# A change to a kernel

A Trainium2 kernel in raw Bass. Each change is traced through the code before it is run; then its result is given, and at the end why.

## The inputs

From the reference program:

~~~python
D_MODEL = 2048
BATCH = 1
SEQ = 256
DEPTH = 1
N_META = 16
RWKV_HEAD = 64
RWKV_HEADS = D_MODEL // RWKV_HEAD
RWKV_DIM = RWKV_HEADS * RWKV_HEAD
DECAY_LORA = 96
ICL_LORA = 96
GATE_LORA = 256
DECAY_SCALE = math.exp(-0.5)
GN_EPS = 64e-5
POOL_WINDOWS = (2, 4, 8, 16)
POOL_GROUPS = len(POOL_WINDOWS)
POOL_DIM = D_MODEL // 2
POOL_GROUP_DIM = POOL_DIM // POOL_GROUPS
N_BRANCHES = 2
RWKV_SPLITS = (RWKV_DIM, RWKV_DIM, RWKV_DIM, DECAY_LORA, ICL_LORA, GATE_LORA)
RWKV_COLS = sum(RWKV_SPLITS)
IN_COLS = RWKV_COLS + POOL_DIM + N_BRANCHES * D_MODEL
PEER_HEADS = 8
PEER_TOPK = 16
N_KEYS = 128
N_EXPERTS = N_KEYS * N_KEYS
PEER_KEY_DIM = 256
PEER_HALF = PEER_KEY_DIM // 2
PEER_BLOCK = 128
DN_ALPHA = (2.0 * DEPTH) ** 0.25
DN_BETA = (8.0 * DEPTH) ** -0.25
LN_EPS = 1e-5
kernel_name = 'hybrid_rwkv7_pool_peer_deepnorm'
_drawn_inputs = setup_inputs
def setup_inputs(seed: int = 0) -> dict:
    key = jax.random.key(seed)
    ks = iter(jax.random.split(key, 40))
    nrm = lambda shape, scale: jax.random.normal(next(ks), shape, jnp.float32) * scale
    uni = lambda shape, lo, hi: jax.random.uniform(next(ks), shape, jnp.float32, lo, hi)
    L, D = DEPTH, D_MODEL
    return {
        'x': nrm((BATCH, SEQ, D), 1.0),
        'meta_tokens': nrm((N_META, D), 1.0),
        'ln_in_g': 1.0 + nrm((D,), 0.05),
        'ln_in_b': nrm((D,), 0.05),
        'w_in': nrm((L, D, IN_COLS), D ** -0.5),
        'mu_shift': uni((L, RWKV_COLS), 0.0, 1.0),
        'w0': uni((L, RWKV_DIM), -4.0, 2.0),
        'w_w2': nrm((L, DECAY_LORA, RWKV_DIM), DECAY_LORA ** -0.5),
        'a0': nrm((L, RWKV_DIM), 0.5),
        'w_a2': nrm((L, ICL_LORA, RWKV_DIM), ICL_LORA ** -0.5),
        'w_g2': nrm((L, GATE_LORA, RWKV_DIM), GATE_LORA ** -0.5),
        'k_k': 0.85 + nrm((L, RWKV_DIM), 0.05),
        'k_a': 1.0 + nrm((L, RWKV_DIM), 0.05),
        'r_k': nrm((L, RWKV_HEADS, RWKV_HEAD), 0.1),
        'gn_g': 1.0 + nrm((L, RWKV_DIM), 0.05),
        'gn_b': nrm((L, RWKV_DIM), 0.05),
        'w_pool': nrm((L, POOL_GROUPS, POOL_GROUP_DIM, POOL_GROUP_DIM), POOL_GROUP_DIM ** -0.5),
        'pool_scale': 1.0 + nrm((L, POOL_DIM), 0.1),
        'b_gate': nrm((L, N_BRANCHES, D), 0.1),
        'w_branch_a': nrm((L, RWKV_DIM, D), RWKV_DIM ** -0.5),
        'w_branch_b': nrm((L, POOL_DIM, D), POOL_DIM ** -0.5),
        'w_out': nrm((L, D, D), DN_BETA * D ** -0.5),
        'ln1_g': 1.0 + nrm((L, D), 0.05),
        'ln1_b': nrm((L, D), 0.05),
        'w_q_peer': nrm((L, D, PEER_HEADS * PEER_KEY_DIM), D ** -0.5),
        'sub_keys': nrm((L, 2, N_KEYS, PEER_HALF), PEER_HALF ** -0.5),
        'u_table': nrm((L, N_EXPERTS, D), D ** -0.5),
        'v_table': nrm((L, N_EXPERTS, D), DN_BETA),
        'ln2_g': 1.0 + nrm((L, D), 0.05),
        'ln2_b': nrm((L, D), 0.05),
    }
def setup_inputs(seed=0):
    import zlib
    import numpy as np
    out = dict(_drawn_inputs(seed))
    spreads = {}
    factors = {}
    for name, (base, spread) in spreads.items():
        noise = np.random.default_rng([zlib.crc32(name.encode()), seed]).standard_normal(out[name].shape)
        drawn = base * np.exp(spread * noise) if base else spread * noise
        out[name] = __import__('jax').numpy.asarray(drawn.astype(out[name].dtype))
    for name, factor in factors.items():
        out[name] = (out[name] * factor).astype(out[name].dtype)
    return out
~~~

## The kernel

This version passes the check below. Parts that the changes do not touch are left out, as marked.

~~~python
import concourse.bass as bass
from concourse import mybir
from contextlib import ExitStack
import numpy as np
F32 = mybir.dt.float32
I32 = mybir.dt.int32
U32 = mybir.dt.uint32
F32R = mybir.dt.float32r
ALU = mybir.AluOpType
ACT = mybir.ActivationFunctionType
AX = mybir.AxisListType
P = 128
D = 2048
KT = D // P
META = 16
SEQ = 256
T = META + SEQ
TT = SEQ // P
HEAD = 64
PAIRS = D // P
CH = 64
NCH = 5
TP = NCH * CH
PAD = TP - T
# ... lines 25 to 74 left out
class Core:
# ... lines 76 to 93 left out
    def open_weights(self, w, ctx):
# ... lines 95 to 99 left out
        self.halves = [(W, h, i * D + b * P) for b in range(PAIRS) for i in range(3) for h in range(2)]
        self.halves += [(W, h, POOL0 + j * P) for j in range(POOL_DIM // P) for h in range(2)]
        self.merge_at = len(self.halves)
# ... lines 103 to 105 left out
    def open_routing(self):
# ... lines 107 to 123 left out
        self.ef, self.ex = self.over("expert_sides", [P, 2, TOPK], small + 640), self.over("expert_f", [P, TOPK], small + 768)
# ... lines 125 to 164 left out
    def round_half(self, act, g):
        wait(act, self.s_used, g - 2)
        act.wait_ge(self.s_raw[g % 3], 16 * (g // 3) + 16)
        self.nc.scalar.copy(self.w_high[g % 3][:].bitcast(F32R), self.w_raw[g % 3][:]).then_inc(self.s_rounded, 1)
    def rest_half(self, dve, g):
        dve.wait_ge(self.s_rounded, g + 1)
        rest_bits(self.nc.vector, self.w_rest[g % 3][:], self.w_raw[g % 3][:], self.w_high[g % 3][:]).then_inc(self.s_split, 1)
def wait(eng, sem, value):
    if not isinstance(value, int) or value > 0:
        eng.wait_ge(sem, value)
# ... lines 175 to 178 left out
def split(nc, high, low, x):
# ... lines 180 to 187 left out
def front_stage(k, w):
    nc = k.nc
    with ExitStack() as ctx:
# ... lines 191 to 205 left out
        pp = [k.ps(f"lora_project{i}", [P, T], ctx) for i in range(4)]
# ... lines 207 to 258 left out
        def _(pe):
# ... lines 260 to 317 left out
            for kt in range(KT):
# ... lines 319 to 321 left out
                mm = product(nc, k.project[0][:, 0:T], (k.w_high[g][:, kh, :], k.w_rest[g][:, kh, :]),
# ... lines 323 to 326 left out
        def _(act):
# ... lines 328 to 377 left out
            for g in range(3):
                k.round_half(act, g)
# ... lines 380 to 398 left out
        def _(dve):
# ... lines 400 to 411 left out
                d()
                v.reciprocal(rs[0:n, i, 0:1], rs[0:n, i, 0:1]).then_inc(s_var, 1)
            def first_var():
                dve.wait_ge(s_squares, 1)
                v.tensor_scalar(squares, squares, 1.0 / D, LN_EPS, ALU.mult, ALU.add)
                d()
                v.reciprocal(rs[:, 1, 0:1], squares).then_inc(s_first_var, 1)
            def centre(i, own):
                x, n = tiles[i]
                x = x[:, own]
                dve.wait_ge(s_rstd, i // 2 + 1)
                v.tensor_scalar(x, x, mv[0:n, i, 0:1], rs[0:n, i, 1:2], ALU.subtract, ALU.mult).then_inc(s_h, 1)
            def rounded(n):
                t, q = PIECES[n]
                own, at = slice(4 * q, 4 * q + 4), slice(META + t * P, META + (t + 1) * P)
                dve.wait_ge(s_ev, n + 1)
                v.tensor_copy(k.hT_high[:, own, at].bitcast(F32R), turned[t][:, own, :])
                d()
                rest_bits(v, k.hT[:, own, at], turned[t][:, own, :], k.hT_high[:, own, at]).then_inc(s_hT, 1)
            def rest_lora(g, own=slice(0, POOL0 - LORA0)):
                at = slice(QK * g, QK * g + QK)
                return rest_bits(v, lrest[:, at, own], lraw[:, at, own], lhigh[:, at, own])
            wide = lambda c: gb[:, c * KT:(c + 1) * KT].rearrange("p (k a) -> p k a", a=1).to_broadcast((P, KT, META))
            dve.wait_ge(s_meta, 16)
            measure(0)
            centre(0, slice(0, D))
            dve.wait_ge(s_x[1], 16)
            measure(2, first_var)
            dve.wait_ge(s_gb, 1)
            dve.wait_ge(s_turn, 1)
            v.tensor_tensor(meta_turned[:], tp[0][:, 0:KT * META].rearrange("p (k t) -> p k t", t=META), wide(0), ALU.mult).then_inc(s_meta_ev, 1)
            centre(2, slice(0, 512))
            centre(2, slice(512, D))
            d()
            v.tensor_tensor(meta_turned[:], meta_turned[:], wide(1), ALU.add)
            rounded(0)
            v.tensor_copy(k.hT_high[:, :, 0:META].bitcast(F32R), meta_turned[:])
            d()
            rest_bits(v, k.hT[:, :, 0:META], meta_turned[:], k.hT_high[:, :, 0:META]).then_inc(s_hT, 1)
            dve.wait_ge(s_wround, 1)
            rest_lora(0, FIRST).then_inc(s_wsplit, 1)
            rounded(1)
            dve.wait_ge(s_wround, 2)
            for own in OTHERS:
                ins = rest_lora(0, own)
            ins.then_inc(s_wsplit, 1)
            for g in range(1, 4):
                rounded(2 * g)
                rounded(2 * g + 1)
                dve.wait_ge(s_wround, g + 2)
                rest_lora(g).then_inc(s_wsplit, 1)
            dve.wait_ge(s_pv, 1)
            v.tensor_copy(k.vec[:, 0:8, :], pv[:, 0:P].rearrange("p (v r) -> p v r", r=16))
            v.tensor_copy(k.vec[:, 8:NRAW, :], pv[:, P:P + 64].rearrange("p (v r) -> p v r", r=16))
            v.tensor_copy(k.pool_scale[:], pv[:, P + 64:P + 72])
            v.tensor_scalar(k.om_lora[:], k.mu_lora[:], -1.0, 1.0, ALU.mult, ALU.add).then_inc(s_om, 1)
            d()
            v.tensor_scalar(k.vec[:, V_OMR:V_OMV + 1, :], k.vec[:, V_MUR:V_MUV + 1, :], -1.0, 1.0, ALU.mult, ALU.add)
            v.tensor_scalar(k.vec[:, V_W0H:V_A0H + 1, :], k.vec[:, V_W0:V_A0 + 1, :], 0.5, None, ALU.mult)
            v.tensor_scalar(k.vec[:, V_KAH, :], k.vec[:, V_KA, :], 0.5, None, ALU.mult)
            v.tensor_scalar(k.vec[:, V_KAC, :], k.vec[:, V_KA, :], -0.5, 1.0, ALU.mult, ALU.add)
            for g in range(3):
                k.rest_half(dve, g)
            def mix(n):
                i = ORDER4[n]
                c = k.lora_tiles[i][1]
                dve.wait_ge(s_own, n + 1)
                v.scalar_tensor_tensor(out=k.lora[0:c, i, 1:T], in0=pp[i][0:c, 0:T - 1], scalar=k.mu_lora[0:c, i:i + 1],
                                       in1=k.lora[0:c, i, 1:T], op0=ALU.mult, op1=ALU.add).then_inc(s_mix, 1)
            def residual(g, op, t):
                v.tensor_tensor(k.h[:, t, :], k.h[:, t, :], g, op)
            dve.wait_ge(s_wide, 32)
            dve.wait_ge(s_turn, 1 + 4 * TT)
            residual(gam, ALU.mult, 0)
            mix(0)
            residual(gam, ALU.mult, 1)
            mix(1)
            d()
            residual(bet, ALU.add, 0)
            mix(2)
# ... lines 492 to 498 stand in the diff
    ("u", 3, 3), ("T", 4, 2), ("s", 3, 3), ("r", 4, 3), ("bo", 0, 1), ("f", 11, 0),
    ("u", 4, 3), ("Z", 5, 2), ("gr", 0, 1), ("s", 4, 3), ("T", 5, 2), ("t", 0, 1), ("gr", 1, 1), ("r", 0, 2), ("rb", 0, 1),
# ... lines 501 to 515 stand in the diff
)
WINDOWS_AT = ((1, 0), (1, 2))
GATES = 4
CARRIED = (1, 2, 3)
STREAM = ("split", "f", "e")
def schedule(order, units):
    for b in range(-1, PAIRS + 5):
        for name, i, stage in order:
            p = b - stage
            if 0 <= p < (PAIRS + 5 if name in STREAM else PAIRS):
                units[name](i, p, p % 2)
def pool_window(nc, a, scratch, length):
    n, d = nc.vector, nc.vector.drain
    x, size, c0, at = a, 1, 0, 0
    d()
    while size < length:
        y = scratch[at]
        n.tensor_tensor(y[:, c0 + size:T], x[:, c0 + size:T], x[:, c0:T - size], ALU.add)
        d()
        x, c0, size, at = y, c0 + size, 2 * size, 1 - at
    return n.scalar_tensor_tensor(out=a[:, META:], in0=x[:, META:T], scalar=1.0 / length, in1=a[:, META:], op0=ALU.mult, op1=ALU.subtract)
def rwkv_stage(k, w):
    nc = k.nc
    with ExitStack() as ctx:
        sb = lambda name, shape: k.sb(name, shape, ctx=ctx)
        two = lambda name, shape: [sb(f"{name}{i}", shape) for i in range(2)]
        three = lambda name, shape: [sb(f"{name}{i}", shape) for i in range(3)]
        HK = KT // 2
        ww2, wa2, wg2 = sb("w_decay2", [DECAY_LORA, P]), sb("w_rate2", [ICL_LORA, P]), sb("w_gate2", [P, 2, P])
        eps = sb("group_norm_eps", [P, 1])
        r, kx, v = two("r", [P, TP]), two("k", [P, TP]), two("v", [P, TP])
        sg, am, cs, csm = sb("decay_sigmoid", [P, TP]), sb("rate", [P, TP]), sb("decay_sum", [P, TP]), sb("decay_sum_prev", [P, TP])
        pe_, pi, pm = sb("decay_prod", [P, TP]), sb("decay_prod_inv", [P, TP]), sb("decay_prod_prev", [P, TP])
        kn, sq, rn = sb("k_for_norm", [P, TP]), sb("k_square", [P, TP]), sb("k_rnorm", [P, TP])
        k2, t1, rk = sb("k_mixed", [P, TP]), sb("k_scale", [P, TP]), sb("r_k_prod", [P, TP])
        gate, bon = three("gate", [P, SEQ]), three("bonus", [P, SEQ])
        ast, rst = two("A_st", [P, NCH, CH]), three("R_st", [P, NCH, CH])
        bst, kst, vst = (sb(n, [P, NCH, CH]) for n in ("B_st", "K_st", "V_st"))
        ends = two("chunk_decay", [P, NCH])
        ltd, lto, zs = (sb(n, [P, NCH, CH]) for n in ("LT_diag", "LT_off", "Z_st"))
        xs, yz = sb("X_blocks", [P, NCH, HALF]), sb("Y_LX_blocks", [P, 2, NCH, HALF])
        yb, lx = yz[:, 0], yz[:, 1]
        mt, ys = two("MT_st", [P, NCH, CH]), two("Y_st", [P, NCH, CH])
        rbk, tok = two("RBKT_st", [P, 8, CH]), two("BKV_by_token", [P, 3 * NCH - 2, CH])
        rhs, u, spc, s = sb("rhs", [P, CH]), sb("U", [P, CH]), sb("S_decayed", [P, CH]), two("S", [P, CH])
        yc, ysq, rstd = sb("y", [P, SEQ]), sb("y_square", [P, SEQ]), sb("y_rstd", [P, SEQ])
        pr = k.project
        low = k.ps("low_rank", [P, 512], ctx)
        inv = [k.ps(f"invert{i}", [P, 512], ctx) for i in range(3)]
        ch = [k.ps(f"chain{i}", [P, 512], ctx) for i in range(2)]
        c3 = lambda t, n=CH: t.rearrange("p (c t) -> p c t", t=n)
        names = ("lora_w", "own", "shifted", "lora_mm", "sig", "csum", "exps",
                 "ksq", "norm", "nroot", "rk", "bonus", "bonr", "st", "kst", "vst", "endc", "gram",
                 "maskT", "off", "mtr", "gram2", "rbr", "tok_mm", "tok", "X", "Y", "Z", "Zst", "WT", "Yfull",
                 "rhs", "rhsc", "U", "Uc", "Snew", "S", "Yo", "Yc", "sqr", "var", "vsqrt",
                 "done", "zero", "rst", "y", "yhigh", "sg", "rate")
        q = {n: k.sem(f"r_{n}") for n in names}
        n_zero = 6
        ones = k.const[:, C_ONES:C_ONES + P]
        turn, center = k.const[:, C_IST:C_IST + CH], k.const[:, C_CEN:C_CEN + CH]
        upper, lower = k.const[:, C_BLK:C_BLK + 1], k.const[:, C_BLK + 1:C_BLK + 2]
        heads = (slice(0, HEAD), slice(HEAD, P))
        real = slice(PAD, TP)
        flat = lambda t: t[:].rearrange("p c t -> p (c t)")[:, real]
        rhs_ps, u_ps, var_ps = ch[0][:, 0:CH], ch[0][:, CH:2 * CH], ch[0][:, 256:512]
        s_ps, y_ps = inv[0][:, TP:TP + CH], ch[1][:, P:P + SEQ]
        def mask(c0, n):
            return k.const[:, c0:c0 + CH].rearrange("p (c t) -> p c t", c=1).to_broadcast((P, n, CH))
        def block_mask(c0, n):
            return k.const[:, c0:c0 + HALF].rearrange("p (c t) -> p c t", c=1).to_broadcast((P, n, HALF))
        def by_head(out, wts, x, start=True, stop=True):
            for h in heads:
                mm = nc.tensor.matmul(out[h], wts[h], x[h], start=start, stop=stop)
            return mm
        def by_token(par, n, c):
            return tok[par][:, n * (NCH - 1) + c, :]
        def chunks(i):
            return range(1 if (1 << i) >= META else 0, NCH)
        Wg = w["w_g2"][0].rearrange("(j p) c -> p j c", p=P)
        block = ctx.enter_context(nc.Block())
        @block.sync
        def _(sp):
            for b in range(PAIRS):
# ... lines 599 to 604 left out
            for g in range(PAIRS * 6, k.merge_at + GATES + 3):
# ... lines 606 to 612 left out
        def _(pe):
            at, lead = [KT], [KT]
            def f(n, b, par):
                for _ in range(n):
# ... lines 617 to 621 left out
                    if g == k.merge_at + GATES:
# ... lines 623 to 627 left out
                    t0 = META if g >= k.merge_at else 0
                    mm = product(nc, pr[tile % 2][:, 0:T - t0], (k.w_high[g % 3][:, kh, :], k.w_rest[g % 3][:, kh, :]),
                                 (k.hT_high[:, kt, t0:T], k.hT[:, kt, t0:T]), kt == 0, kt == KT - 1)
# ... lines 631 to 633 left out
            def lw(_, p, par):
# ... lines 635 to 637 left out
                nc.tensor.matmul(low[:, 0:T], ww2[:], k.lora[0:DECAY_LORA, 0, :], start=True, stop=True).then_inc(q["lora_mm"], 1)
            def la(_, p, par):
                wait(pe, q["sig"], p * 3 + 1)
                nc.tensor.matmul(low[:, 0:T], wa2[:], k.lora[0:ICL_LORA, 1, :], start=True, stop=True).then_inc(q["lora_mm"], 1)
            def lg(_, p, par):
                wait(pe, q["sig"], p * 3 + 2)
                for j in range(2):
                    mm = nc.tensor.matmul(low[:, 0:SEQ], wg2[:, j, :], k.lora[:, 2 + j, META:T], start=(j == 0), stop=(j == 1))
                mm.then_inc(q["lora_mm"], 1)
            def nm(_, p, par):
                wait(pe, q["sig"], p * 3 + 3)
                wait(pe, q["ksq"], p + 1)
                nc.tensor.matmul(low[:, 0:T], ones, sq[:, real], start=True, stop=True).then_inc(q["norm"], 1)
# ... lines 651 to 682 left out
            def Z(i, p, par):
# ... lines 684 to 693 left out
                mm.then_inc(q["Z"], 1)
# ... lines 695 to 717 left out
            def output(c, p, par):
# ... lines 719 to 723 left out
                by_head(y, u, rbk[par][:, c - 1, :], start=False).then_inc(q["Yo"], 1)
# ... lines 725 to 728 left out
            def s_(c, p, par):
                wait(pe, q["Uc"], p * 5 + c + 1)
                if c < NCH - 1:
                    if c == 0:
                        wait(pe, q["off"], min(p + 2, PAIRS))
# ... lines 734 to 737 left out
            def gv(_, p, par):
                wait(pe, q["sqr"], p + 1)
                if p + 1 < PAIRS:
                    wait(pe, q["Uc"], p * 5 + 6)
                nc.tensor.matmul(var_ps, ones, ysq[:], start=True, stop=True).then_inc(q["var"], 1)
            schedule(PE_ORDER, {"f": f, "lw": lw, "la": la, "lg": lg, "nm": nm, "bo": bo, "gr": gr, "rb": rb, "t": t,
                                "Z": Z, "T": T_, "r": r_, "u": u_, "s": s_, "gv": gv})
            f(3 * KT, PAIRS + 5, 0)
        @block.scalar
        def _(act):
            def sp_(u, b, par):
                if 3 <= b * 6 + u < k.merge_at + 2:
                    k.round_half(act, b * 6 + u)
            def e(i, p, par):
                if p >= PAIRS:
                    return
                o = (V_OMR, V_OMK, V_OMV)[i]
                t = (r, kx, v)[i][par]
                if i == 0:
                    wait(act, q["st"], p - 1)
                    wait(act, q["rst"], p - 1)
                wait(act, k.s_used, p * 6 + 2 * i + 2)
                nc.scalar.activation(t[:, real], pr[(3 * p + i) % 2][:, 0:T], ACT.Copy, scale=k.vec[:, o, p:p + 1]).then_inc(q["own"], 1)
            def kn_(_, p, par):
                wait(act, q["shifted"], p * 3 + 3)
                wait(act, q["st"], p)
                nc.scalar.activation(kn[:, real], kx[par][:, real], ACT.Copy, scale=k.vec[:, V_KK, p:p + 1])
            def sq_(_, p, par):
                wait(act, q["shifted"], p * 3 + 3)
                wait(act, q["norm"], p)
                nc.scalar.activation(sq[:, real], kx[par][:, real], ACT.Square, scale=k.vec[:, V_KK, p:p + 1]).then_inc(q["ksq"], 1)
            def lw(_, p, par):
                wait(act, q["csum"], p)
                wait(act, q["lora_mm"], p * 3 + 1)
                nc.scalar.activation(sg[:, real], low[:, 0:T], ACT.Tanh, scale=0.5, bias=k.vec[:, V_W0H, p:p + 1]).then_inc(q["sig"], 1)
                wait(act, q["sig"], p * 3 + 1)
                nc.scalar.activation(sg[:, real], sg[:, real], ACT.Copy, scale=0.5, bias=0.5).then_inc(q["sg"], 1)
            def la(_, p, par):
                wait(act, q["st"], p)
                wait(act, q["lora_mm"], p * 3 + 2)
                nc.scalar.activation(am[:, real], low[:, 0:T], ACT.Tanh, scale=0.5, bias=k.vec[:, V_A0H, p:p + 1]).then_inc(q["sig"], 1)
            def lg(_, p, par):
                wait(act, q["done"], p - 2)
                wait(act, q["lora_mm"], p * 3 + 3)
                nc.scalar.copy(gate[p % 3][:], low[:, 0:SEQ]).then_inc(q["sig"], 1)
            def lt(_, p, par):
                wait(act, q["rk"], p)
                wait(act, q["sig"], p * 3 + 2)
                nc.scalar.activation(t1[:, real], am[:, real], ACT.Identity, scale=k.vec[:, V_KAH, p:p + 1],
                                     bias=k.vec[:, V_KAC, p:p + 1]).then_inc(q["rate"], 1)
            def ex(_, p, par):
                wait(act, q["endc"], p)
                wait(act, q["rst"], p)
                wait(act, q["csum"], p + 1)
                nc.scalar.activation(pe_[:, real], cs[:, real], ACT.Exp, scale=-DECAY)
                nc.scalar.activation(pi[:, real], cs[:, real], ACT.Exp, scale=DECAY)
                nc.scalar.activation(pm[:, real], csm[:, real], ACT.Exp, scale=-DECAY).then_inc(q["exps"], 1)
            def nm(_, p, par):
                wait(act, q["st"], p)
                wait(act, q["norm"], p + 1)
                nc.scalar.activation(rn[:, real], low[:, 0:T], ACT.Sqrt).then_inc(q["nroot"], 1)
            def ab(_, p, par):
                wait(act, q["shifted"], p * 3 + 3)
                wait(act, q["tok"], p * 2)
                nc.scalar.copy(flat(vst), v[par][:, real]).then_inc(q["vst"], 1)
            def t(j, p, par):
                wait(act, q["tok_mm"], p * 2 + j + 1)
                n = min(8, 3 * NCH - 2 - 8 * j) * CH
                dst = tok[par][:].rearrange("p a b -> p (a b)")[:, 8 * j * CH:8 * j * CH + n]
                nc.scalar.copy(dst, low[:, 0:n]).then_inc(q["tok"], 1)
            def r_(c, p, par):
                wait(act, q["rhs"], p * 5 + c + 1)
                nc.scalar.copy(rhs[:], rhs_ps).then_inc(q["rhsc"], 1)
            def u_(c, p, par):
                wait(act, q["U"], p * 5 + c + 1)
                nc.scalar.copy(u[:], u_ps).then_inc(q["Uc"], 1)
            def y(_, p, par):
                wait(act, q["done"], p)
                wait(act, q["Yo"], p * 4 + 4)
                nc.scalar.activation(ysq[:], y_ps, ACT.Square).then_inc(q["sqr"], 1)
                nc.scalar.copy(yc[:], y_ps).then_inc(q["Yc"], 1)
            def lo(_, p, par):
                wait(act, q["Z"], p * 2)
                wait(act, q["maskT"], p + 1)
                nc.scalar.activation(lto[:], c3(inv[0][:, 0:TP]), ACT.Copy, scale=upper).then_inc(q["off"], 1)
            def yf(_, p, par):
                wait(act, q["Y"], p * LEVELS + LEVELS - 1)
                nc.scalar.activation(ys[par][:, :, 0:HALF], yb[:], ACT.Copy, scale=upper)
                nc.scalar.activation(ys[par][:, :, HALF:CH], yb[:], ACT.Copy, scale=lower).then_inc(q["Yfull"], 1)
            def gv(_, p, par):
                wait(act, q["done"], p)
                wait(act, q["var"], p + 1)
                nc.scalar.activation(rstd[:], var_ps, ACT.Sqrt, scale=1.0 / HEAD, bias=eps[:, 0:1]).then_inc(q["vsqrt"], 1)
                if p == PAIRS - 1:
                    k.round_half(act, k.merge_at + 2)
                    k.round_half(act, k.merge_at + 3)
            def ge(_, p, par):
                wait(act, q["y"], p + 1)
                nc.scalar.copy(k.ya_high[:, p, :].bitcast(F32R), yc[:]).then_inc(q["yhigh"], 1)
            wait(act, q["zero"], n_zero)
            schedule(ACT_ORDER, {"split": sp_, "e": e, "kn": kn_, "sq": sq_, "lw": lw, "la": la, "lt": lt, "lg": lg, "ex": ex, "nm": nm, "ab": ab, "t": t,
                                 "r": r_, "u": u_, "yc": y, "gv": gv, "ge": ge, "lo": lo, "yf": yf})
            for g in range(k.merge_at + 4, k.merge_at + GATES + 2):
                k.round_half(act, g)
        @block.vector
        def _(dve):
            d, n = nc.vector.drain, nc.vector
            def rest(u, b, par):
                if 3 <= b * 6 + u < k.merge_at + 2:
                    k.rest_half(dve, b * 6 + u)
            def window(j):
                pool_window(nc, k.pool_in[:, j, :], r, POOL_WINDOWS[j // 2])
            def e(i, p, par):
                tile = 3 * p + i
                if p >= PAIRS:
                    if tile < k.merge_at // 2:
                        dve.wait_ge(k.s_used, 2 * tile + 2)
                        n.tensor_copy(k.pool_in[:, tile - 3 * PAIRS, :], pr[tile % 2][:, 0:T]).then_inc(q["shifted"], 1)
                    if (p - PAIRS, i) in WINDOWS_AT:
                        for j in range(2):
                            window(2 * WINDOWS_AT.index((p - PAIRS, i)) + j)
                    return
                m = (V_MUR, V_MUK, V_MUV)[i]
                t = (r, kx, v)[i][par][:, PAD + 1:]
                wait(dve, q["own"], p * 3 + i + 1)
                n.scalar_tensor_tensor(out=t, in0=pr[tile % 2][:, 0:T - 1], scalar=k.vec[:, m, p:p + 1], in1=t,
                                       op0=ALU.mult, op1=ALU.add).then_inc(q["shifted"], 1)
            def la(_, p, par):
                wait(dve, q["sg"], p + 1)
                n.tensor_tensor_scan(cs[:, real], k.const[:, C_SCAN + PAD:C_SCAN + TP], sg[:, real], 0.0, ALU.mult, ALU.add)
                d()
                n.tensor_tensor(csm[:, real], cs[:, real], sg[:, real], ALU.subtract).then_inc(q["csum"], 1)
            def lk(_, p, par):
                wait(dve, q["rate"], p + 1)
                n.tensor_tensor(k2[:, real], kx[par][:, real], t1[:, real], ALU.mult)
                d()
                n.scalar_tensor_tensor(out=rk[:, CH:TP], in0=r[par][:, CH:TP], scalar=k.vec[:, V_RK, p:p + 1], in1=k2[:, CH:TP],
                                       op0=ALU.mult, op1=ALU.mult).then_inc(q["rk"], 1)
            def nr(_, p, par):
                d()
                wait(dve, q["nroot"], p + 1)
                n.tensor_scalar(rn[:, real], rn[:, real], 1e-12, None, ALU.max)
                d()
                n.reciprocal(rn[:, real], rn[:, real])
            def bo(_, p, par):
                wait(dve, q["bonus"], p + 1)
                n.tensor_tensor(bon[p % 3][:], low[:, 0:SEQ], v[par][:, CH:TP], ALU.mult).then_inc(q["bonr"], 1)
            def ks(_, p, par):
                d()
                wait(dve, q["exps"], p + 1)
# ... lines 888 to 894 stand in the diff
                n.tensor_tensor(kn[:, real], kn[:, real], rn[:, real], ALU.mult)
                d()
                n.scalar_tensor_tensor(out=k2[:, real], in0=am[:, real], scalar=1.0, in1=kn[:, real], op0=ALU.add, op1=ALU.mult)
                n.tensor_tensor(flat(ast[par]), kn[:, real], pm[:, real], ALU.mult)
                d()
                n.scalar_tensor_tensor(out=flat(bst), in0=k2[:, real], scalar=-0.5, in1=pi[:, real], op0=ALU.mult, op1=ALU.mult).then_inc(q["st"], 1)
            def gr(_, p, par):
                n.tensor_copy(ends[par][:], pe_[:, CH - 1::CH]).then_inc(q["endc"], 1)
                wait(dve, q["gram"], p * 2 + 1)
                n.tensor_tensor(ltd[:], c3(inv[0][:, 0:TP]), mask(C_LEV, NCH), ALU.mult).then_inc(q["maskT"], 1)
            def gm(_, p, par):
                wait(dve, q["gram"], p * 2 + 2)
                n.tensor_tensor(mt[par][:], c3(inv[2][:, 0:TP]), mask(C_SU, NCH), ALU.mult).then_inc(q["mtr"], 1)
            def rb(_, p, par):
                wait(dve, q["gram2"], p + 1)
                n.tensor_tensor(rbk[par][:], c3(inv[1][:]), mask(C_IU, 8), ALU.mult).then_inc(q["rbr"], 1)
            def Z(i, p, par):
                if i == 0:
                    d()
                    n.tensor_tensor(yb[:], ltd[:, :, 0:HALF], ltd[:, :, HALF:CH], ALU.add)
                    d()
                    n.tensor_tensor(yb[:], yb[:], block_mask(C_M1, NCH), ALU.mult)
                    d()
                    n.tensor_tensor(yb[:], yb[:], block_mask(C_M1 + HALF, NCH), ALU.add).then_inc(q["Y"], 1)
                    d()
                    n.transpose(blocks(xs), blocks(yb)).then_inc(q["X"], 1)
                    return
                wait(dve, q["Z"], p * 2 + (1 if i == 1 else 2))
                n0 = chunks(i).start
                if i == 1:
                    n.transpose(blocks(lx), inv[2][:, 0:NCH * HALF])
                expand(i, c3(inv[2][:, n0 * HALF:NCH * HALF], HALF))
            def expand(i, z):
                c0 = chunks(i).start
                z = z.rearrange("p c (b t) -> p c b t", b=1).to_broadcast((P, NCH - c0, 2, HALF))
                level = k.const[:, C_LEV + CH * i:C_LEV + CH * (i + 1)].rearrange("p (c b t) -> p c b t", c=1, b=2).to_broadcast((P, NCH - c0, 2, HALF))
                n.tensor_tensor(zs[:, c0:].rearrange("p c (b t) -> p c b t", b=2), z, level, ALU.mult).then_inc(q["Zst"], 1)
            def blocks(x, c0=0):
                return x[:, c0:, :].rearrange("p c t -> p (c t)")
            def T_(i, p, par):
                wait(dve, q["WT"], p * 5 + i)
                c0 = chunks(i).start
                if i in CARRIED:
                    both = inv[1][:, 0:TP].rearrange("p (c b t) -> p b c t", b=2, t=HALF)
                    n.tensor_tensor(yz[:], yz[:], both, ALU.add).then_inc(q["Y"], 1)
                    d()
                    n.transpose(blocks(xs), blocks(lx))
                    d()
                    expand(i + 1, xs[:, chunks(i + 1).start:, :])
                    return
                add = c3(inv[1][:, c0 * HALF:NCH * HALF], HALF)
                if i == LEVELS - 1:
                    wait(dve, q["Yfull"], p + 1)
                    y = ys[par][:, c0:, HALF:CH]
                    n.tensor_tensor(y, y, add, ALU.add).then_inc(q["Y"], 1)
                    return
                n.tensor_tensor(yb[:, c0:], yb[:, c0:], add, ALU.add).then_inc(q["Y"], 1)
                d()
                n.transpose(blocks(xs, c0), blocks(yb, c0)).then_inc(q["X"], 1)
            def r_(c, p, par):
                if 0 < c < NCH - 1:
                    d()
                    n.tensor_scalar(spc[:], s[c % 2][:], ends[par][:, c:c + 1], None, ALU.mult)
            def s_(c, p, par):
                if c < NCH - 1:
                    d()
                    wait(dve, q["Snew"], p * 4 + c + 1)
                    end, new = ends[par][:, c:c + 1], s[(c + 1) % 2][:]
                    if c:
                        ins = n.scalar_tensor_tensor(out=new, in0=s_ps, scalar=end, in1=spc[:], op0=ALU.mult, op1=ALU.add)
                    else:
                        ins = n.tensor_scalar(new, s_ps, end, None, ALU.mult)
                    ins.then_inc(q["S"], 1)
                    if p == PAIRS - 1 and c in (2, 3):
                        window(c + 2)
            def ge(_, p, par):
                if p == PAIRS - 1:
                    window(6)
                wait(dve, q["vsqrt"], p + 1)
                n.reciprocal(rstd[:], rstd[:])
                if p == PAIRS - 1:
                    k.rest_half(dve, k.merge_at + 2)
            def go(_, p, par):
                d()
                n.scalar_tensor_tensor(out=yc[:], in0=yc[:], scalar=k.vec[:, V_GNG, p:p + 1], in1=rstd[:], op0=ALU.mult, op1=ALU.mult)
                d()
                n.scalar_tensor_tensor(out=yc[:], in0=yc[:], scalar=k.vec[:, V_GNB, p:p + 1], in1=bon[p % 3][:], op0=ALU.add, op1=ALU.add)
                d()
                wait(dve, q["sig"], p * 3 + 3)
                n.tensor_tensor(yc[:], yc[:], gate[p % 3][:], ALU.mult).then_inc(q["y"], 1)
            def gy(_, p, par):
                if p == PAIRS - 1:
                    k.rest_half(dve, k.merge_at + 3)
                wait(dve, q["yhigh"], p + 1)
                rest_bits(n, k.ya_rest[:, p, :], yc[:], k.ya_high[:, p, :]).then_inc(q["done"], 1)
            wait(dve, q["zero"], n_zero)
            schedule(DVE_ORDER, {"split": rest, "e": e, "la": la, "lk": lk, "nr": nr, "bo": bo, "ks": ks, "rs": rs, "kb": kb,
                                 "gr": gr, "gm": gm, "rb": rb, "Z": Z, "T": T_, "r": r_, "s": s_, "ge": ge, "go": go, "gy": gy})
            for g in range(k.merge_at + 4, k.merge_at + GATES + 1):
                k.rest_half(dve, g)
def norm_variance(nc, stats, mv, rs):
    nc.vector.drain()
    nc.vector.bn_aggr(mv, stats)
    nc.vector.drain()
    nc.vector.tensor_scalar(rs[:, 0:1], mv[:, 1:2], LN_EPS, None, ALU.add)
    nc.vector.drain()
    return nc.vector.reciprocal(rs[:, 1:2], rs[:, 0:1])
def norm_refine(nc, rs):
    y, t = rs[:, 2:3], rs[:, 3:4]
    nc.vector.tensor_scalar(t, y, y, rs[:, 0:1], ALU.mult, ALU.mult)
    nc.vector.drain()
    nc.vector.tensor_scalar(t, t, -0.5, 1.5, ALU.mult, ALU.add)
    nc.vector.drain()
    nc.vector.tensor_tensor(y, y, t, ALU.mult)
    nc.vector.drain()
def norm_centre(nc, out, x, mv, gamma):
    return nc.vector.scalar_tensor_tensor(out=out, in0=x, scalar=mv[:, 0:1], in1=gamma, op0=ALU.subtract, op1=ALU.mult)
def norm_scale(nc, x, rs, beta):
    return nc.vector.scalar_tensor_tensor(out=x, in0=x, scalar=rs[:, 2:3], in1=beta, op0=ALU.mult, op1=ALU.add)
def quarter(c):
    return slice(c * 512, (c + 1) * 512)
def row_broadcast(v):
    return v.rearrange("(a d) -> a d", a=1).to_broadcast((P, D))
def merge_stage(k, w):
    nc = k.nc
    groups = len(POOL_WINDOWS)
    with ExitStack() as ctx:
        HK = KT // 2
        parts = [(n, h) for n, kts in enumerate((KT, KT, KT, KT // 2)) for h in range(kts // HK)]
        PARTS = len(parts)
        gt = [k.sb(f"merge_gates{i}", [P, 2, SEQ], ctx=ctx) for i in range(2)]
        ps = [[k.project[n] if (i, n) in ((0, 0), (0, 1)) else k.ps(f"merge_ps{i}{n}", [P, 512], ctx) for n in range(4)] for i in range(2)]
        wm = k.pool_mix
        earlier = list(k.sems)
        s_wm, s_mix, s_window = [k.sem(f"pool_wm{g}") for g in range(groups)], k.sem("pool_mixed"), k.sem("pool_window")
        sums = [k.const[:, i * T:(i + 1) * T] for i in range(2)]
        s_yb_high, s_yb = k.sem("pool_y_high"), k.sem("pool_y")
        s_gate, s_sum, s_high, s_done = k.sem("merge_gate"), k.sem("merge_sum"), k.sem("merge_high"), k.sem("merge_done")
        first, last = k.merge_at, k.merge_at + KT * PARTS
        out_parts = [[k.out_part(x, i) for i in range(2)] for x in (k.hT, k.hT_high)]
        gates_read = last - PARTS + 4
        k.release_sems(earlier)
        block = ctx.enter_context(nc.Block())
        def mixed(m):
            return ps[1][m // 2][:, m % 2 * SEQ:m % 2 * SEQ + SEQ]
        @block.sync
        def _(sp):
            for g in range(groups):
                sp.dma_start(wm[:, g, :, :], w["w_pool"][0, g].rearrange("(j p) d -> p j d", p=P)).then_inc(s_wm[g], 16)
            for g in range(first + GATES + 3, last):
                k.load_half(sp, g)
                if g == first + 14:
                    for i in range(2):
                        k.load_out(sp, w, i)
            for g in range(2, 4):
                sp.wait_ge(k.s_out_split, g - 1)
                k.load_out(sp, w, g)
        @block.tensor
        def _(pe):
            def tile(m, n, xs, between=None):
                hs = [j for j, (o, _) in enumerate(parts) if o == n]
                for j in hs:
                    g = first + m * PARTS + j
                    pe.wait_ge(k.s_split, g + 1)
                    for kh in range(HK):
# ... lines 1060 to 1065 left out
            def mix():
                for g in range(groups):
# ... lines 1068 to 1070 left out
                    for j in range(2):
                        for i in range(2):
                            mm = nc.tensor.matmul(mixed(2 * g + j), wm[:, g, i, j * P:(j + 1) * P], k.pool_in[:, 2 * g + i, META:T],
                                                  start=(i == 0), stop=(i == 1))
                        mm.then_inc(s_mix, 1)
            h = (k.hT_high[:, :, META:T], k.hT[:, :, META:T])
# ... lines 1077 to 1096 left out
        def _(act):
            for m in range(KT):
                for j, (n, h) in enumerate(parts):
                    g = first + m * PARTS + j
                    if first + GATES + 2 <= g + 3 < last:
                        k.round_half(act, g + 3)
# ... lines 1103 to 1123 left out
        def _(dve):
# ... lines 1125 to 1132 left out
            for m in range(KT):
                for j, (n, h) in enumerate(parts):
                    g = first + m * PARTS + j
                    if first + GATES + 1 <= g + 3 < last:
                        k.rest_half(dve, g + 3)
# ... lines 1138 to 1179 left out
def experts(k, h, t, j, side=TOPK):
    v, d, n = k.nc.vector, k.nc.vector.drain, j.stop - j.start
    pf, hot, ef, ex = k.pf[:, :, j], k.hot[:, :, j, 0:side], k.ef[:, :, j], k.ex[:, j]
# ... lines 1183 to 1197 left out
    v.scalar_tensor_tensor(out=ex, in0=ef[:, 0], scalar=float(N_KEYS), in1=ef[:, 1], op0=ALU.mult, op1=ALU.add)
    d()
    return v.tensor_copy(k.idx[:, t, h, j], ex)
# ... lines 1201 to 1243 left out
def route(k, dve, h, t):
    v, d = k.nc.vector, k.nc.vector.drain
    sv, si, sif, cand, tv, ti, pij, pf, hot, ef, ex = k.sv, k.si, k.sif, k.cand, k.tv, k.ti, k.pij, k.pf, k.hot, k.ef, k.ex
# ... lines 1247 to 1268 left out
    v.scalar_tensor_tensor(out=ex[:], in0=ef[:, 0], scalar=float(N_KEYS), in1=ef[:, 1], op0=ALU.mult, op1=ALU.add)
    d()
    v.tensor_copy(k.idx[:, t, h, :], ex[:]).then_inc(k.s_idx, 1)
# ... lines 1272 to 1874 left out
def program(nc, w, out):
    ctx = ExitStack()
    with ctx:
# ... lines 1878 to 1885 left out
        k.hT_high = k.sb("hT_high", [P, KT, T], align=ROW_ALIGN)
        with ExitStack() as front:
            k.const = k.sb("constants", [P, NCONST], ctx=front)
            k.vec = k.sb("vectors", [P, NVEC, PAIRS], ctx=front)
# ... lines 1890 to 1892 left out
            k.hT = k.sb("hT", [P, KT, T], ctx=front)
            k.lora = k.sb("lora", [P, 4, T], ctx=front)
# ... lines 1895 to 1899 left out
            k.pool_in = k.sb("pool_in", [P, POOL_DIM // P, T], ctx=front)
# ... lines 1901 to 1911 left out
            k.s_out_round, k.s_out_split, k.s_out_used = (k.sem(f"out_{n}", kept=True) for n in ("rounded", "split", "used"))
# ... lines 1913 to 1955 left out
~~~

## The check

Each version is built for the chip and then run in the instruction-level simulator with its race detector on. The run must end, and the outputs must be finite and agree with the reference within bounds. A version can fail by a data race, a semaphore race, a deadlock, NaN or inf, wrong values, a read of memory that it has not written, or a refusal by the build. The simulator fills memory that was never written with NaN and refuses most reads of bytes that still belong to an earlier tile. The race detector takes semaphore waits and drains, with what follows from them, as order. Queue order serves between TensorE's matmuls and transposes, except in the row-tile case below; on another engine it does not order a compute instruction's write after an earlier compute instruction's read, whatever the distance. It also counts as data races, when nothing orders them, two engines on one PSUM bank and 32-partition quadrant, reads included; two matmuls from different row tiles of one tiling mode into one bank and quadrant; and two Pool instructions in which different Q7 cores both read or both write the same 16 partitions, the cores being counted from each operand's start partition. A wait on an engine's compute instruction covers its earlier compute instructions. Most reads of SBUF or PSUM bytes last written under another tensor's name are refused, padding included.

## Change 1, to the kernel above

~~~diff
--- before.py
+++ after.py
@@ -492,7 +492,7 @@
             residual(bet, ALU.add, 1)
             mix(3)
 PE_ORDER = (
-    ("t", 1, 2), ("u", 0, 3), ("Z", 1, 2), ("gv", 0, 4), ("lw", 0, 1), ("f", 10, 0),
+    ("t", 1, 2), ("u", 0, 3), ("Z", 1, 2), ("f", 2, 0), ("gv", 0, 4), ("lw", 0, 1), ("f", 8, 0),
     ("s", 0, 3), ("T", 1, 2), ("r", 1, 3), ("la", 0, 1), ("f", 6, 0),
     ("u", 1, 3), ("T", 2, 2), ("s", 1, 3), ("r", 2, 3), ("lg", 0, 1), ("f", 10, 0),
     ("u", 2, 3), ("T", 3, 2), ("s", 2, 3), ("r", 3, 3), ("nm", 0, 1), ("f", 11, 0),
@@ -501,15 +501,15 @@
 )
 ACT_ORDER = (
     ("lo", 0, 2), ("t", 1, 2), ("u", 0, 3), ("e", 2, 1), ("gv", 0, 4), ("lw", 0, 1), ("split", 3, 0), ("ab", 0, 1), ("sq", 0, 1),
-    ("r", 1, 3), ("kn", 0, 1), ("la", 0, 1), ("lt", 0, 1), ("e", 0, 0), ("ge", 0, 4),
-    ("u", 1, 3), ("split", 4, 0), ("r", 2, 3), ("ex", 0, 1), ("lg", 0, 1), ("split", 5, 0),
+    ("r", 1, 3), ("kn", 0, 1), ("la", 0, 1), ("lt", 0, 1), ("e", 0, 0),
+    ("u", 1, 3), ("ge", 0, 4), ("split", 4, 0), ("r", 2, 3), ("ex", 0, 1), ("lg", 0, 1), ("split", 5, 0),
     ("u", 2, 3), ("r", 3, 3), ("nm", 0, 1), ("split", 0, -1),
     ("u", 3, 3), ("r", 4, 3), ("e", 1, 0), ("split", 1, -1), ("yf", 0, 2),
     ("u", 4, 3), ("split", 2, -1), ("yc", 0, 3), ("t", 0, 1), ("r", 0, 2),
 )
 DVE_ORDER = (
     ("rb", 0, 2), ("Z", 1, 2), ("split", 2, 0), ("ge", 0, 4), ("e", 2, 1), ("s", 0, 3), ("r", 1, 3), ("T", 1, 2),
-    ("go", 0, 4), ("split", 3, 0), ("la", 0, 1), ("s", 1, 3), ("r", 2, 3), ("T", 2, 2), ("gy", 0, 4), ("lk", 0, 1), ("split", 4, 0), ("e", 0, 0),
+    ("go", 0, 4), ("split", 3, 0), ("s", 1, 3), ("r", 2, 3), ("T", 2, 2), ("la", 0, 1), ("gy", 0, 4), ("lk", 0, 1), ("split", 4, 0), ("e", 0, 0),
     ("s", 2, 3), ("r", 3, 3), ("T", 3, 2), ("ks", 0, 1), ("split", 5, 0), ("nr", 0, 1),
     ("s", 3, 3), ("T", 4, 2), ("bo", 0, 1), ("kb", 0, 1), ("rs", 0, 1), ("e", 1, 0), ("split", 0, -1),
     ("Z", 5, 2), ("gr", 0, 1), ("T", 5, 2), ("Z", 0, 1), ("gm", 0, 1), ("split", 1, -1),
@@ -888,7 +888,7 @@
                 n.tensor_tensor(flat(kst), k2[:, real], pi[:, real], ALU.mult).then_inc(q["kst"], 1)
             def rs(_, p, par):
                 wait(dve, q["exps"], p + 1)
-                wait(dve, q["Yo"], (p - 1) * 4)
+                wait(dve, q["Yo"], (p - 2) * 4)
                 n.tensor_tensor(rst[p % 3][:, 1:], c3(r[par][:, CH:TP]), c3(pe_[:, CH:TP]), ALU.mult).then_inc(q["rst"], 1)
             def kb(_, p, par):
                 d()
~~~

### Trace

1. Hunks in order.
   - `PE_ORDER`: `("f", 10, 0)` becomes `("f", 2, 0)` ahead of `gv` and `lw`, with `("f", 8, 0)` after them. This touches the `pr` banks, `var`, `low`.
   - `ACT_ORDER`: `("ge", 0, 4)` moves from before to after `("u", 1, 3)`. This touches `yc`, `ya_high`, `y`, `yhigh`.
   - `DVE_ORDER`: `("la", 0, 1)` moves behind `s(1,3)`, `r(2,3)`, `T(2,2)`. This touches `cs`, `csm`, `csum`.
   - `rs`: the `Yo` wait falls from `(p - 1) * 4` to `(p - 2) * 4`. This touches `rst[p % 3]`.

2. What does the moved `f(2)` write? The counter starts at `at = [KT]` = 16, because the front stage ran tile 0. The row sums are 2+8+6+10+11+11 = 48 k-steps a block, which is three tiles. Block b therefore starts at k-step 16+48b, the first step of tile 3b+1. The write goes to `pr[tile % 2]` with start flag `kt == 0`. For b=0 that is tile 1, for b=4 tile 13, for b=15 tile 46.

3. Who last read that bank? Tile 3b-1 has the same parity. It is i=2 of pair b-1, evacuated by `("e", 2, 1)` in the same block b. ACT reads it for `own`; DVE reads `pr[tile % 2][:, 0:T - 1]` and increments `shifted`. Tile 3b+1 may start only after tile 3b-1 is read, so `shifted` must have reached 3b. At b=4 this is 12, whose last increment comes from `e(2)` of pair 3, tile 11. The wait line of `f` lies in the omitted lines 623-627. No printed PE wait ahead of `f` supplies this order: `gv` waits on `sqr` and `Uc` only. The head of `lw` is omitted too, but it now stands behind `f(2)`.

4. Can DVE reach `e(2,1)` while PE stands in `f(2)`? The DVE order is `rb(0,2)`, `Z(1,2)`, `split(2,0)`, `ge(0,4)`, `e(2,1)`. `ge` executes `wait(dve, q["vsqrt"], p + 1)`. For b=0 to 3, stage 4 gives p<0 and `ge` is skipped, so these blocks go through. At b=4, p=0, DVE needs `vsqrt` ≥ 1 before it reaches `e(2)` of pair 3.

5. Who gives `vsqrt`? Only ACT `gv`, after `wait(act, q["var"], p + 1)`. `var` is incremented only by PE `gv`: `nc.tensor.matmul(var_ps, ones, ysq[:], ...).then_inc(q["var"], 1)`. In the old order PE reached `gv` before any `f` of the block. Now `gv(0,4)` follows `f(2)`. At b=4 the loop is: PE `f(2)` needs `shifted` 12; DVE sits in `ge(0)` and needs `vsqrt` 1; ACT sits in `gv(0)` and needs `var` 1; PE issues that matmul only after `f(2)`. ACT's own `e(2,1)` precedes its `gv`, so the ACT half of the evacuation is free, but the DVE half is not. None of the four can advance.

6. Does the `rs` wait free `rst` too early? `R_st` has three copies (`three("R_st", ...)`), so slot p%3 was last used by pair p-3. `Yo` counts four a pair, so `(p - 2) * 4` covers pairs 0 to p-3: p=3 waits 4, p=15 waits 52. The old wait might also have covered `rbk[par]`, which `output` of pair p-2 reads and DVE `rb(p)` overwrites. `rb(p)` waits `gram2` ≥ p+1, and the PE `rb(0,1)` unit ends its block after `u(4,3)` and `s(4,3)`. Where `output` is called is omitted, but its `u` operand confines it to the stage-3 units, so the `gram2` wait covers it.

7. Does moving `la` stall anything? ACT `ex` waits `csum` p+1 after its `r(2,3)`. DVE first needs `s(1,3)` (`Snew`, from PE after ACT's `u(1,3)`) and `T(2,2)` (`WT`). Those feeders precede `ex` on ACT, so this hunk adds no printed cycle.

8. Does the later ACT `ge` stall? It waits `y`, made by DVE `go`, which stands before DVE `s(1,3)`. ACT `u(1,3)` needs `S` from `s(0,3)`, also before `go`. DVE `gy` still waits `yhigh` before reading `yc`, and the next ACT write of `yc` waits `done` ≥ p. Closed.

9. Weighing: the order and buffer edits in steps 6 to 8 hold on the printed lines. The `f(2)` edit closes a cycle through `shifted`, `vsqrt` and `var`, on every schedule from block 4. If the omitted guard of `f` did not exist, the same move would instead be an unordered write over a bank DVE still has to read, but the passing version needs that guard. The forecast is a deadlock.

Verdict before the run: it deadlocks (chance of passing: 5 in 100).

### Result

The version deadlocked.

~~~text
DeadlockException: Deadlock detected!
simulate(): machine quiescent with 43 timeline(s) still parked — deadlock:
  core 0 I-11614: parked on SemWait { wait: SyncWait { sync_type: semaphore, id: 183, ant_name: Some("r_vsqrt"), wait_mode: sem_ge_imm, wait_value: Some(16), wait_reg: None }, receive_overhead_ns: 7 }
  core 0 I-11644: parked on SemWait { wait: SyncWait { sync_type: semaphore, id: 96, ant_name: Some("barrier_Pool_Activation_PE_DVE_SP_gather"), wait_mode: sem_ge_imm, wait_value: Some(4), wait_reg: None }, receive_overhead_ns: 8 }
  core 0 I-7968: parked on SemWait { wait: SyncWait { sync_type: semaphore, id: 104, ant_name: Some("w_half_split"), wait_mode: sem_ge_imm, wait_value: Some(115), wait_reg: None }, receive_overhead_ns: 29 }
[cut]
~~~

## Trying a fix

`I-11614` is parked on `r_vsqrt` ≥ 16: DVE `ge` of pair 15, block 19. `I-7968` waits `w_half_split` ≥ 115, so PE wants half 114; the list is cut there. `merge_at` is 16*6 + 16 = 112, and the split streams stop below 114. Half 114 is rounded only in ACT `gv` after `var` 16, and its rest is made only in DVE `ge` after `vsqrt` 16. The new `("f", 2, 0)` consumes 114 before PE `gv` gives `var` 16. Step 5 has the `var`–`vsqrt` link, but its block 4 and `shifted` are wrong: `lead` likely skips 16 steps, so block 19 starts at 48*19 = 912, tile 57. A repair must split 114 before block 19. Widening both streams keeps the early `f`; half 115 can stay, being first needed in `f(8)`, behind `gv`.

~~~diff
--- before.py
+++ after.py
@@ -747,5 +747,5 @@
         def _(act):
             def sp_(u, b, par):
-                if 3 <= b * 6 + u < k.merge_at + 2:
+                if 3 <= b * 6 + u < k.merge_at + 3:
                     k.round_half(act, b * 6 + u)
             def e(i, p, par):
@@ -830,5 +830,4 @@
                 nc.scalar.activation(rstd[:], var_ps, ACT.Sqrt, scale=1.0 / HEAD, bias=eps[:, 0:1]).then_inc(q["vsqrt"], 1)
                 if p == PAIRS - 1:
-                    k.round_half(act, k.merge_at + 2)
                     k.round_half(act, k.merge_at + 3)
             def ge(_, p, par):
@@ -844,5 +843,5 @@
             d, n = nc.vector.drain, nc.vector
             def rest(u, b, par):
-                if 3 <= b * 6 + u < k.merge_at + 2:
+                if 3 <= b * 6 + u < k.merge_at + 3:
                     k.rest_half(dve, b * 6 + u)
             def window(j):
@@ -973,6 +972,4 @@
                 wait(dve, q["vsqrt"], p + 1)
                 n.reciprocal(rstd[:], rstd[:])
-                if p == PAIRS - 1:
-                    k.rest_half(dve, k.merge_at + 2)
             def go(_, p, par):
                 d()
~~~

Half 114 now falls to `("split", 0, -1)` in block 18 on ACT and DVE, once each and still in order. It needs `s_used` 112, which PE reaches in that block's fourth `f`, as in earlier blocks. PE `f(2)` then passes to `gv`, and half 115 follows through `gv` and `gy`. The risks are the left-out load loop, which might hold half 114 back, and a race from the other hunks that the deadlock hid; both look small. Chance of passing: 85 in 100.

The patched version passed the check.

The patch cures the fault: half 114's split no longer waits on pair 15's variance, and the early `f` stays. What it gives up is that half's late slot; its split now runs in block 18, ahead of pair 15's `gv` and `ge`. Half 115 would need the same widening, or its split ahead of the `var` and `vsqrt` waits, if the early `f` exceeded eight steps. The try miscounts one unit: with block 18 starting at k-step 864, half 111 ends 32 steps in, which is the block's fifth `f` (2+8+6+10 = 26, then 11), because the change cuts the first `f` in two. Its "must split 114 before block 19" is too strict: splitting it in block 19 ahead of the `var` wait on ACT and the `vsqrt` wait on DVE would also break the cycle. The `lead` reading and PE as owner of `I-7968` rest on left-out lines; no hunk was tested alone, and nothing ran on a chip.

## Why change 1 failed

The rule is that of a circular semaphore wait: a producer may not stand behind a wait that can be satisfied only after its own consumer has run. It comes from the code's waits. Before the change, PE's `gv` preceded all of the block's `f` steps, so pair 15's variance never depended on a late split. A chip would hang too (not run); the Trainium skill's page on debugging hangs lists unsatisfiable semaphore waits as a cause.

The trace in hindsight. The forecast was right, by a partly wrong cause: step 1's `f(2)`-before-`gv` move and step 5's `vsqrt`/`var` links are real, but PE's missing need was a half's split.

Step 5, "PE `f(2)` needs `shifted` 12": false; blocks 4 to 18 went through, and the patched version keeps `f(2)` while changing no `shifted` order.
Step 2, "starts at k-step 16+48b": false at block 19, where it gives 928, half 116, at which `f` likely stops (left out); the half that was missing starts at 912.
Step 3, "`shifted` must have reached 3b": falls with step 2; from tile 3b the earlier tile in that bank is 3b-2, which `e(1,0)` reads in block b-1, before DVE's `ge` of block b.
Step 9, "on every schedule from block 4": false; block 19.

Steps 3 and 6 leaned on left-out lines. The patched version's pass accepts the `rs` wait and the `la` and `ge` moves together, none of them alone.

To carry over. When a scheduled unit moves ahead of another on one engine, run the last trips too: code under `if p == PAIRS - 1` can place the moved unit's producer behind a wait whose signal now comes only after the moved unit.
